# A change to a kernel

A Trainium2 kernel in raw Bass. Each change is traced through the code before it is run; then its result is given, and at the end why.

## The inputs

From the reference program:

~~~python
D_MODEL = 1024
BATCH = 1
SEQ = 512
DEPTH = 1
GRID_W = 64
CTX_LEN = 256
ATTN_HEADS = 4
ATTN_QK_DIM = 64
ATTN_V_DIM = 2 * ATTN_QK_DIM
ATTN_WIDTH = ATTN_HEADS * ATTN_V_DIM
QKV_WIDTH = 3 * ATTN_WIDTH
AXIS_DIM = ATTN_QK_DIM // 2
ROPE_THETA = 10000.0
Q_BLOCK = 128
POOL_WIDTH = D_MODEL - ATTN_WIDTH
POOL_WINDOWS = (2, 4, 8, 16)
N_POOL_GROUPS = len(POOL_WINDOWS)
POOL_GROUP = POOL_WIDTH // N_POOL_GROUPS
IN_WIDTH = QKV_WIDTH + POOL_WIDTH
N_EXPERTS = 64
TOP_K = 8
N_GROUPS = 8
TOPK_GROUPS = 4
EXPERT_DIM = 256
SHARED_DIM = 256
ROUTED_SCALE = 2.5
EXPERT_BLOCK = 256
EPS = 1e-6
kernel_name = "hybrid_diffattn_pool_moe_dit_layer"
_drawn_inputs = setup_inputs
def setup_inputs(seed: int = 0) -> dict:
    key = jax.random.key(seed)
    ks = jax.random.split(key, 32)
    f32 = jnp.float32
    L, D, E, F, FS = DEPTH, D_MODEL, N_EXPERTS, EXPERT_DIM, SHARED_DIM
    def nrm(k, shape, scale=1.0):
        return jax.random.normal(k, shape, f32) * scale
    def gain(k, shape, s=0.05):
        return 1.0 + s * jax.random.normal(k, shape, f32)
    return {
        "x": nrm(ks[0], (BATCH, SEQ, D)),
        "c": nrm(ks[1], (BATCH, D)),
        "ctx": nrm(ks[2], (BATCH, CTX_LEN, D)),
        "c_ctx": nrm(ks[3], (D,)),
        "w_ada": nrm(ks[4], (L, D, 6 * D), D ** -0.5),
        "b_ada": nrm(ks[5], (L, 6 * D), 0.01),
        "g_pre_mix": gain(ks[6], (L, D)),
        "g_post_mix": gain(ks[7], (L, D)),
        "g_pre_ffn": gain(ks[8], (L, D)),
        "g_post_ffn": gain(ks[9], (L, D)),
        "w_in": nrm(ks[10], (L, D, IN_WIDTH), D ** -0.5),
        "lambda_q1": nrm(ks[11], (L, ATTN_QK_DIM), 0.1),
        "lambda_k1": nrm(ks[12], (L, ATTN_QK_DIM), 0.1),
        "lambda_q2": nrm(ks[13], (L, ATTN_QK_DIM), 0.1),
        "lambda_k2": nrm(ks[14], (L, ATTN_QK_DIM), 0.1),
        "g_subln": gain(ks[15], (L, ATTN_V_DIM)),
        "w_pool": nrm(ks[16], (L, N_POOL_GROUPS, POOL_GROUP, POOL_GROUP), POOL_GROUP ** -0.5),
        "b_pool": nrm(ks[17], (L, POOL_WIDTH), 0.01),
        "pool_scale": gain(ks[18], (L, POOL_WIDTH), 0.1),
        "w_out": nrm(ks[19], (L, D, D), D ** -0.5),
        "w_router": nrm(ks[20], (L, D, E), D ** -0.5),
        "router_bias": nrm(ks[21], (L, E), 0.01),
        "w_e_gate": nrm(ks[22], (L, E, D, F), D ** -0.5),
        "w_e_up": nrm(ks[23], (L, E, D, F), D ** -0.5),
        "w_e_down": nrm(ks[24], (L, E, F, D), F ** -0.5),
        "w_sh_gate": nrm(ks[25], (L, D, FS), D ** -0.5),
        "w_sh_up": nrm(ks[26], (L, D, FS), D ** -0.5),
        "w_sh_down": nrm(ks[27], (L, FS, D), FS ** -0.5),
    }
def setup_inputs(seed=0):
    import zlib
    import numpy as np
    out = dict(_drawn_inputs(seed))
    spreads = {}
    factors = {}
    for name, (base, spread) in spreads.items():
        noise = np.random.default_rng([zlib.crc32(name.encode()), seed]).standard_normal(out[name].shape)
        drawn = base * np.exp(spread * noise) if base else spread * noise
        out[name] = __import__('jax').numpy.asarray(drawn.astype(out[name].dtype))
    for name, factor in factors.items():
        out[name] = (out[name] * factor).astype(out[name].dtype)
    return out
~~~

## The kernel

This version passes the check below. Parts that the changes do not touch are left out, as marked.

~~~python
from contextlib import ExitStack
import concourse.bass as bass
import numpy as np
from concourse import mybir
F32 = mybir.dt.float32
F32R = mybir.dt.float32r
I32 = mybir.dt.int32
U32 = mybir.dt.uint32
ALU = mybir.AluOpType
ACT = mybir.ActivationFunctionType
AX = mybir.AxisListType.X
P = 128
D = 1024
KD = D // P
T = 512
NT = T // P
# ... lines 17 to 20 left out
HEADS = 4
E = 64
TOPK = 8
# ... lines 24 to 28 left out
SCALE = 64 ** -0.5
# ... lines 30 to 32 left out
NE = E + 1
SUB = 64
MAXB = 128
PAIRS = MAXB // 2
# ... lines 37 to 45 left out
C_ID = 0
C_EPS = C_ID + P
FIRST = C_EPS + 1
C_TRI = FIRST
C_ONE = C_TRI + P
C_IOTA = C_ONE + P
# ... lines 52 to 54 left out
C_HALF = C_U + 1
C_LO = C_HALF + 1
C_FAC = C_LO + P
C_QUART = C_FAC + 64
NCONST = C_QUART + 1
def constants():
# ... lines 61 to 72 left out
    c[:, C_ONE:C_ONE + P] = 1.0
# ... lines 74 to 79 left out
    c[:, C_LO:C_LO + P] = (p + 1)[None]
# ... lines 81 to 89 left out
def build(nc, a, hbuf, sums, out):
    with ExitStack() as ctx:
        def sb(name, shape, dt=F32):
            return ctx.enter_context(nc.sbuf_tensor(name, shape, dt))
        def sem(name):
            return ctx.enter_context(nc.semaphore(name))
        xres = sb("xres", [P, NT, D])
        cst = sb("cst", [P, NCONST])
        rows = sb("rows", [P, 4096])
# ... lines 99 to 101 left out
        ltab = sb("ltab", [1, E], I32)
        slot_idx = sb("slot_idx", [P, PAIRS + 4], I32)
        gidx = sb("gidx", [P, 2, 4], I32)
        sidx = sb("sidx", [P, 2], I32)
        slot_w = sb("slot_w", [P, PAIRS + 4])
        xg0 = sb("xg0", [P, D])
        brow = sb("brow", [P, E])
        counts = sb("counts", [P, 5, E])
        base = nc.sbuf_base
        with ExitStack() as first:
            def sb1(name, shape, dt=F32):
                return first.enter_context(nc.sbuf_tensor(name, shape, dt))
            ring = sb1("ring", [P, 24576])
# ... lines 115 to 129 left out
        psum = ctx.enter_context(nc.psum_tensor("psum", [P, 4096], F32))
        pp = [psum[:, 1024 * i:1024 * i + 1024] for i in range(4)]
        lamv = lamtab[:, 0:256].rearrange("p (i n) -> p i n", i=4)
        tab = lamtab[0:1, 0:P + 16].bitcast(I32)
        ident = cst[:, C_ID:C_ID + P]
        ones = cst[:, C_ONE:C_ONE + P]
        w_in = ring[:, 8192:24576].rearrange("p (k n) -> p k n", k=KD)
        wa = [r.rearrange("p (k n) -> p k n", k=2)
              for r in (ring[:, 0:4096], ring[:, 4096:8192], heads[:, 0:4096], heads[:, 4096:8192])]
        ada2 = ring[:, 4096:4608]
        wrow = [ring[:, 2048 * i:2048 * i + 2048] for i in range(2)]
        part = ring[:, 4096:8192]
        grow = ring[:, 0:3072].rearrange("p (r n) -> p r n", r=3)
        ctx_in = heads[:, 8192:10240].rearrange("p (c d) -> p c d", c=NC_)
        xn = rows[:, :].rearrange("p (b k q) -> p b k q", b=4, k=KD)
        hxT = actT[:, 0:4096].rearrange("p (k t) -> p k t", k=KD)
        hcT = actT[:, 4096:6144].rearrange("p (k t) -> p k t", k=KD)
        qT = heads[:, 0:2048].rearrange("p (h t) -> p h t", h=HEADS)
        kT = heads[:, 2048:5120].rearrange("p (h t) -> p h t", h=HEADS)
        pT = heads[:, 5120:7168].rearrange("p (g t) -> p g t", g=4)
        vv = heads[:, 7168:10240].rearrange("p (c n) -> p c n", c=NKEY)
        raw = rows[:, 0:1024].rearrange("p (b t) -> p b t", b=2)
        swp = rows[:, 1024:1536]
        sumA = rows[:, 1536:1536 + TP]
        sumB = rows[:, 2064:2064 + TP]
# ... lines 155 to 161 stand in the diff
        hTt = [r.rearrange("p (k t) -> p k t", k=KD)
               for r in (rope[:, 0:1024], heads[:, 7168:8192], heads[:, 8192:9216], heads[:, 9216:10240])]
        oall = ring[:, 22528:24576].rearrange("p (t h n) -> p t h n", t=NT, h=HEADS)
        poolT = actT[:, 0:2048].rearrange("p (g t) -> p g t", g=4)
        headT = actT[:, 2048:3072].rearrange("p (b h q) -> p b h q", b=2, h=HEADS)
        arow = rows[:, :].rearrange("p (r n) -> p r n", r=4)
        w_r = actT[:, 3072:3584].rearrange("p (k e) -> p k e", k=KD)
        kept = heads[:, 6144:7168]
        sct = kept[:, 0:256].rearrange("p (c e) -> p c e", c=NT)
        selt = kept[:, 256:512].rearrange("p (c e) -> p c e", c=NT)
        rt = heads[:, 0:1280].rearrange("p (s n) -> p s n", s=5)
        m8 = heads[:, 1280:1536]
        tnb = heads[:, 1536:1792]
        lsum = actT[:, 5952:5984].rearrange("p (u s) -> p u s", s=2)
        rl = actT[:, 5984:6016].rearrange("p (u s) -> p u s", s=2)
        ratio = actT[:, 6016:6032]
        nmx = actT[:, 6032:6036].rearrange("p (b s) -> p b s", b=2)
        mx = actT[:, 6104:6108].rearrange("p (b s) -> p b s", b=2)
        gsub8 = actT[:, 6038:6039]
        wk = kept[:, 864:896]
        e8 = kept[:, 896:928]
        posm = kept[:, 512:768].rearrange("p (c e) -> p c e", c=NT)
# ... lines 184 to 192 stand in the diff
        xg = [xg0[:], xg1[:]]
        xT = xres[:, 0:2, :].rearrange("p b (k q) -> p b k q", k=KD)
        ysb = xres[:, 2:4, :]
        cur_d = rows[:, 0:2048].rearrange("p (j n) -> p j n", j=FJ)
        ysh = [rope[:, 0:1024], xres[:, 2, :], xres[:, 3, :], rows[:, 0:1024]]
        x1b = wring[:, 5 * EW:5 * EW + NT * D].rearrange("p (t n) -> p t n", t=NT)
        sg_sh = rows[:, 2048:2304]
        hmid_sh = rows[:, 2304:2560]
        hT_sh = rows[:, 2560:3072].rearrange("p (b j q) -> p b j q", b=2, j=FJ)
        sg = rows[:, 2048:2304]
        hmid = rows[:, 2304:2560]
        hTb = rows[:, 2560:2816].rearrange("p (j q) -> p j q", j=FJ)
        sc2 = vec[:, 0:16].rearrange("p (k s) -> p k s", s=2)
        c2 = vec[:, 16:32].rearrange("p (s k) -> p s k", s=2)
        gcol = vec[:, 32:40]
# ... lines 208 to 224 left out
        btab = vec[:, 176:180]
# ... lines 226 to 270 left out
        s_poolout = sem("pool_out")
# ... lines 272 to 280 left out
        s_oe = sem("attention_evacuated")
# ... lines 282 to 285 left out
        s_y = sem("out_projection")
        s_yk = sem("out_projection_kept")
        s_yrs = sem("y_rms")
        s_x1 = sem("x1_ready")
        s_hrs = sem("h_rms")
        s_h = sem("h_ready")
        s_htp = sem("h_transposed")
        s_hte0 = sem("hT_evacuated")
        s_lg = sem("router_logits")
        s_lge = sem("router_exponentials")
        s_sel = sem("selection")
        s_e8 = sem("experts_in_order")
        s_wq = sem("scores_of_selected")
        s_wkr = sem("weights_summed")
        s_sh_st = [sem(f"shared_rows_stored{i}") for i in range(NT)]
        s_rk = sem("ranks")
        s_bt = sem("block_columns")
        s_btr = sem("block_rows")
# ... lines 304 to 312 stand in the diff
        s_gt = [sem(f"gathered{i}") for i in range(2)]
        s_x1b = sem("mixed_rows_loaded")
        s_xte = sem("block_transposed")
        s_raw = sem("slot_tokens_kept")
        s_sel2 = sem("slot_tokens_by_quarter")
        s_gu = sem("gate_up")
        s_sil = sem("block_silu")
        s_hm = sem("hidden")
        s_ht = sem("hidden_transposed")
        s_hte = sem("hidden_evacuated")
        s_dn = sem("down")
        s_yev = sem("down_evacuated")
        s_scat = sem("scattered")
        s_routed = sem("all_scattered")
        s_zero = sem("zeros_ready")
# ... lines 328 to 331 left out
        s_mixed = [sem(f"mixed_rows_stored{i}") for i in range(NT)]
# ... lines 333 to 336 left out
        s_cd = sem("dve_order")
# ... lines 338 to 340 left out
        UNITS = NT * HEADS
# ... lines 342 to 345 left out
        def _(sp):
            wada = kp(a["w_ada"][0], KD)
            sp.dma_start(ctx_in, a["ctx"].rearrange("b (c p) d -> p (b c) d", p=P)).then_inc(s_ctx, 16)
            sp.dma_start(xres[:], a["x"].rearrange("b (c p) d -> p (b c) d", p=P)).then_inc(s_x, 16)
# ... lines 350 to 373 left out
            sp.dma_start(brow[:], a["router_bias"].to_broadcast([P, E])).then_inc(s_rb, 16)
# ... lines 375 to 383 left out
            def load(n):
                load_gate_up(n)
                load_down(n)
# ... lines 387 to 391 left out
                sp.sem_inc(s_wdn, 1)
            def arrived(n):
                gate_up_arrived(n)
                down_arrived(n)
            def last_gate_up_of(n):
                return sp.value_load(ltab[0:1, n - 1:n], min_val=NT + 1, max_val=PAIRS + NT)
            def last_down_of(n):
                return last_gate_up_of(n) + 1
            sp.wait_ge(s_zero, 1)
            sp.dma_start(sums[T:2 * T].rearrange("(p r) (h n) -> p (r h) n", p=P, h=2),
                         zeros.rearrange("p (a n) -> p a n", a=1).to_broadcast([P, 2 * NT, 512]))\
              .then_inc(s_sum0, 16)
            sp.wait_ge(s_adr, 8)
            sp.wait_ge(s_adre, 8)
# ... lines 406 to 419 stand in the diff
            load(3)
            sp.wait_ge(s_lg, NT)
# ... lines 422 to 428 stand in the diff
                gate_up_arrived(n - 2)
                if n > NB:
                    down_arrived(n - 3)
                if n == NB:
                    sp.wait_ge(s_gu, NT)
                else:
                    if n == NB + 1:
                        sp.wait_ge(s_tab, 1)
                    sp.wait_ge(s_gu, last_gate_up_of(n - NB))
                load_gate_up(n)
                if n == NB + 1:
                    sp.wait_ge(s_dn, NT)
                if n > NB + 1:
                    sp.wait_ge(s_dn, last_down_of(n - 1 - NB))
# ... lines 443 to 451 left out
            for t in range(ADDED, NT):
                sp.wait_ge(s_mixed[t], 16)
# ... lines 454 to 463 left out
        def _(pool):
            pool.wait_ge(s_ad2, 1)
            pool.dma_start(rope[:], a["rope"]).then_inc(s_rot, 16)
            pool.dma_start(cst[:, FIRST:], a["consts"][:, FIRST:]).then_inc(s_small, 16)
# ... lines 468 to 480 left out
                pool.tensor_tensor(part[:, 2048:], part[:, 2048:], wrow[1], ALU.add).then_inc(s_part[1], 1)
            pool.wait_ge(s_ip, 22)
            pool.memset(zeros, 0.0).then_inc(s_zero, 1)
            hrows = hbuf.rearrange("t (h n) -> (t h) n", h=4)
            def gather(p, q, set_by):
                pool.wait_ge(s_gi, set_by)
                pool.sem_inc(s_pgo, 1)
                for s in range(4):
                    pool.indirect_dma_start(xg[q][:, 256 * s:256 * s + 256], None, hrows,
                                            bass.IndirectOffsetOnAxis(gidx[:, q, s:s + 1].bitcast(U32), 0),
                                            bounds_check=4 * T - 1, oob_is_err=False).then_inc(s_gt[q], 16)
            def scatter(p, q, rows_of_pair, indices_set):
                pool.wait_ge(s_si, indices_set)
                pool.sem_inc(s_pgo, 1)
# ... lines 495 to 502 stand in the diff
                    .then_inc(s_wq, 1)
            for t in range(NT):
                score_of_selected(t)
            pool.wait_ge(s_htp, NT)
# ... lines 507 to 513 stand in the diff
            pool.wait_ge(s_sum0, 16)
            pool.wait_ge(s_adre, 8)
            scatter(-3, 0, arow[:, 3], 1)
            for t in range(NT):
                pool.wait_ge(s_sh_st[t], 16)
            nb = pool.value_load(ntab[0:1, 0:1], min_val=E, max_val=MAXB - 1)
            pairs = pool.snap((nb + 1) // 2)
            with pool.Fori(0, pairs, 2) as i:
                for q in range(2):
                    gather(i + (q + 2), q, i + (q + 2))
                    n_landed = pool.snap(i * 16 + (16 * q + 16))
                    pool.wait_ge(s_scat, n_landed)
                    scatter(i + (q - 2), q, ysb[:, q], i + (q + 1))
            turns = pool.snap((pairs + 1) // 2)
            n_landed = pool.snap(turns * 32 + 16)
# ... lines 529 to 538 left out
            for t in range(ADDED):
                pool.wait_ge(s_mixed[t], 16)
# ... lines 541 to 546 left out
        def _(act):
            order = [0]
            def then(ins):
                order[0] += 1
                ins.then_inc(s_ca, 1)
                act.wait_ge(s_ca, order[0])
            act.dma_start(c2[:, 0, :], a["c"][0].rearrange("(p k) -> p k", k=KD)).then_inc(s_c, 16)
            act.dma_start(c2[:, 1, :], a["c_ctx"].rearrange("(p k) -> p k", k=KD)).then_inc(s_c, 16)
            act.dma_start(cst[:, 0:FIRST], a["consts"][:, 0:FIRST]).then_inc(s_cst, 16)
# ... lines 556 to 559 left out
            for t in range(NC_ + NT):
# ... lines 561 to 564 left out
                src = ctx_in[:, t, :] if t < NC_ else xres[:, t - NC_, :]
                then(act.activation(actT[:, 0:D], src, ACT.Square, accum_out=ssq[:, t:t + 1]))
            act.wait_ge(s_cst, 16)
            act.activation(rstd, ssq, ACT.Sqrt, scale=1.0 / D, bias=cst[:, C_EPS:C_EPS + 1]).then_inc(s_sq, 1)
# ... lines 569 to 574 left out
            for n in range(22):
# ... lines 576 to 587 left out
                if n in HALF_ROWS:
                    k = HALF_ROWS.index(n)
                    act.wait_ge(s_wrow[1], 16 * (k + 1))
                    act.activation(wrow[1], wrow[1], ACT.Copy, scale=sc2[:, k, 0:1]).then_inc(s_pmul, 1)
# ... lines 592 to 594 left out
            def exponentials(u, s):
# ... lines 596 to 600 left out
                act.activation(e12[u % 3][:, s, :], psum[:, c0:c0 + KEYS], ACT.Exp, bias=nmx[:, u % 2, s:s + 1],
                               scale=SCALE, accum_out=lsum[:, u, s:s + 1]).then_inc(s_exp, 1)
# ... lines 603 to 608 left out
            def keep_head_rows(u):
                t, h = divmod(u, HEADS)
                act.wait_ge(s_o, u + 1)
                act.activation(oall[:, t, h, :], pp[3][:, KEYS // 2:512], ACT.Copy, scale=rl[:, u, 0:1])\
                   .then_inc(s_oe, 1)
            def head_squares(u):
                t, h = divmod(u, HEADS)
                act.wait_ge(s_oe, u + 1)
                act.activation(junk[:, (u % 2) * P:(u % 2) * P + P], oall[:, t, h, :], ACT.Square,
# ... lines 618 to 620 left out
            for k in range(UNITS + 3):
                if k >= 3:
                    keep_head_rows(k - 3)
                if 2 <= k < UNITS + 2:
                    keep_probabilities(k - 2)
                if k < UNITS:
# ... lines 627 to 630 left out
            act.wait_ge(s_osq, UNITS)
            act.activation(orst, ossq, ACT.Sqrt, scale=1.0 / P, bias=cst[:, C_EPS:C_EPS + 1]).then_inc(s_ors, 1)
            def keep_heads_turned(t):
                act.wait_ge(s_oT, t + 1)
                if t >= 2:
                    act.wait_ge(s_y, t - 1)
                act.activation(headT[:, t % 2], pp[2][:, 512 * (t % 2):512 * (t % 2) + 512]
                               .rearrange("p (h q) -> p h q", h=HEADS), ACT.Copy, scale=gsub8).then_inc(s_cat, 1)
            def y_rms(t):
                act.wait_ge(s_y, t + 1)
                then(act.activation(junk, pp[t % 2], ACT.Square, accum_out=yssq[:, t:t + 1]))
                act.activation(yrst[:, t:t + 1], yssq[:, t:t + 1], ACT.Sqrt, scale=1.0 / D,
                               bias=cst[:, C_EPS:C_EPS + 1]).then_inc(s_yrs, 1)
            def h_rms(t):
                act.wait_ge(s_x1, t + 1)
                then(act.activation(junk, xres[:, t, :], ACT.Square, accum_out=hssq[:, t:t + 1]))
                act.activation(hrst[:, t:t + 1], hssq[:, t:t + 1], ACT.Sqrt, scale=1.0 / D,
                               bias=cst[:, C_EPS:C_EPS + 1]).then_inc(s_hrs, 1)
            def keep_h_turned(t):
                act.wait_ge(s_htp, t + 1)
                act.copy(hTt[t], pp[3].rearrange("p (k t) -> p k t", k=KD)).then_inc(s_hte0, 1)
            def logit_exponentials(t):
                act.wait_ge(s_lg, t + 1)
                act.activation(rt[:, 0, t * E:(t + 1) * E], pp[3][:, 0:E], ACT.Exp, scale=-1.0).then_inc(s_lge, 1)
            def table_of(func):
                then(act.activation(vec[:, 188:189], cst[:, C_EPS:C_EPS + 1], func))
            def shared_silu(n):
                act.wait_ge(s_gu, n + 1)
                if n:
                    act.wait_ge(s_hm, n)
                act.activation(sg_sh, pp[2][:, 512 * (n % 2):512 * (n % 2) + F], ACT.Silu).then_inc(s_sil, 1)
            def shared_keep(n):
                act.wait_ge(s_ht, n + 1)
                if n >= 2:
                    act.wait_ge(s_dn, n - 1)
# ... lines 666 to 676 stand in the diff
            def copy_down(e, w0):
                act.wait_ge(s_wdn, e + 2)
                for j in range(FJ):
                    act.copy(cur_d[:, j, :], wring[:, bass.ds(w0 + j * D, D)]).then_inc(s_cdn, 1)
            def gather_index(p, q):
                act.wait_ge(s_xte, p - 1)
                act.copy(gidx[:, q, :], slot_g[:, bass.ds((p + 1) * 4, 4)]).then_inc(s_gi, 1)
            def scatter_index(p, q):
                act.copy(sidx[:, q:q + 1], slot_idx[:, bass.ds(p + 1, 1)]).then_inc(s_si, 1)
            keep_heads_turned(0)
            keep_heads_turned(1)
            y_rms(0)
            h_rms(0)
            y_rms(1)
            h_rms(1)
# ... lines 692 to 701 left out
            logit_exponentials(1)
            table_of(ACT.Sqrt)
            keep_h_turned(2)
            y_rms(3)
            h_rms(3)
            table_of(ACT.Exp)
            logit_exponentials(2)
            table_of(ACT.Silu)
            act.wait_ge(s_h, NT)
            shared_silu(0)
            keep_h_turned(3)
            table_of(ACT.Exp)
            logit_exponentials(3)
            table_of(ACT.Silu)
            shared_silu(1)
# ... lines 717 to 726 stand in the diff
            act.wait_ge(s_idx, 1)
            act.wait_ge(s_tab, 1)
            act.sem_inc(s_cdn, FJ)
            nb = act.value_load(ntab[0:1, 0:1], min_val=E, max_val=MAXB - 1)
            pairs = act.snap((nb + 1) // 2)
            for n in range(1, NT):
                act.wait_ge(s_sh_st[n], 16)
            def keep_y(n, q, scattered):
                act.wait_ge(s_dn, n)
                act.wait_ge(s_scat, scattered)
                act.copy(ysb[:, q], pp[q]).then_inc(s_yev, 1)
            with act.Fori(0, pairs, 2) as i:
                for q in range(2):
                    gather_index(i + (q + 2), q)
                    e, w0 = down_weights(i + q)
# ... lines 742 to 755 left out
            for t in range(NT):
                act.wait_ge(s_comb, t + 1)
                then(act.activation(fscr[:], acc[:, 0, t, :], ACT.Square, accum_out=fssq[:, t:t + 1]))
                act.activation(frst[:, t:t + 1], fssq[:, t:t + 1], ACT.Sqrt, scale=1.0 / D,
                               bias=cst[:, C_EPS:C_EPS + 1]).then_inc(s_frs, 1)
        @block.tensor
        def _(pe):
# ... lines 763 to 773 left out
            def turn(t):
# ... lines 775 to 777 left out
                for k in range(KD):
                    turned = pe.transpose(pp[t % 2][:, k * P:(k + 1) * P], xn[:, t % 4, k, :], ident)
# ... lines 780 to 786 left out
            for k in range(4):
                last = pe.transpose(pp[3][:, k * P:(k + 1) * P], ada2[:, k * P:(k + 1) * P], ident)
# ... lines 789 to 818 left out
            def modulation_rows():
                pe.wait_ge(s_small, 16 * NSMALL)
                pe.wait_ge(s_poolout, 4)
# ... lines 822 to 828 left out
            def scores(u):
# ... lines 830 to 832 left out
                if u == 1:
                    pe.wait_ge(s_poolout, 2)
# ... lines 835 to 846 left out
            def turn_probabilities(u):
# ... lines 848 to 852 left out
                for c in (3, 4, 5, 0, 1, 2):
                    if c == 0 and u:
                        pe.wait_ge(s_oe, u)
                    o0 = c // 3 * 512 + c % 3 * P
                    last = pe.transpose(pp[3][:, o0:o0 + P], e12[u % 3][:, 0, c * P:(c + 1) * P], ident)
# ... lines 858 to 870 left out
            def turn_heads(t):
# ... lines 872 to 876 left out
                for h in range(HEADS):
                    o0 = 512 * (t % 2) + h * P
                    last = pe.transpose(pp[2][:, o0:o0 + P], oall[:, t, h, :], ident)
                last.then_inc(s_oT, 1)
            def out_heads(t, js):
# ... lines 882 to 886 left out
                if js[-1] == HEADS - 1:
                    last.then_inc(s_y, 1)
            def turn_h(t):
# ... lines 890 to 892 left out
                else:
                    pe.wait_ge(s_oe, UNITS)
                for k in range(KD):
                    last = pe.transpose(pp[3][:, k * P:(k + 1) * P],
                                        y1[:, t % 2, k:D:KD], ident)
                last.then_inc(s_htp, 1)
            def logits(t):
# ... lines 900 to 902 left out
                for k in range(KD):
                    last = pe.matmul(pp[3][:, 0:E], hTt[t][:, k, :], w_r[:, k, :], start=(k == 0), stop=(k == KD - 1))
# ... lines 905 to 909 left out
            for k in range(1, UNITS + 2):
                if k >= 2:
                    turn_probabilities(k - 2)
                if k + 1 < UNITS:
                    scores(k + 1)
                elif k == UNITS - 1:
                    pe.wait_ge(s_exp, 2 * (UNITS - 1))
                    pe.wait_ge(s_wout, 16)
                    out_pool(0, OUT_POOL[0:2])
                else:
                    out_pool(0, OUT_POOL[2 + 3 * (k - UNITS):5 + 3 * (k - UNITS)])
# ... lines 921 to 939 left out
            turn_h(2)
            out_heads(3, (3,))
            logits(2)
            def ranks():
                pe.wait_ge(s_sel, NT)
                o = pp[3][:, 0:(NT + 1) * E].rearrange("p (c e) -> p c e", c=NT + 1)
                before = cst[:, C_TRI:C_TRI + P]
                def later(c):
                    return selt[:, c:c + 1, :].to_broadcast([P, NT - c, E])
                pe.matmul(o[:, 0, :], before, selt[:, 0, :], start=True, stop=True)
                pe.matmul(o[:, 1:, :], ones, later(0), start=True, stop=False)
                pe.matmul(o[:, 1:NT, :], before, selt[:, 1:, :], start=False, stop=False)
                for c in range(1, NT):
                    last = pe.matmul(o[:, c + 1:, :], ones, later(c), start=False, stop=(c == NT - 1))
                last.then_inc(s_rk, 1)
            def table_rows():
                pe.wait_ge(s_bt, 1)
# ... lines 957 to 964 stand in the diff
            def quarters():
                pe.wait_ge(s_raw, 1)
                for s in range(4):
                    for c in range(4):
                        last = pe.matmul(pp[2][32 * c:32 * c + 32, PAIRS * s:PAIRS * s + PAIRS],
                                         cst[:, C_ID + 32 * s:C_ID + 32 * s + 32], vraw[:, 0:PAIRS],
                                         start=True, stop=True)
                last.then_inc(s_sel2, 1)
            def shared_gate_up(n, ks):
                if n == 0:
                    pe.wait_ge(s_w, 1)
                pe.wait_ge(s_hte0, n + 1)
                if n >= 2:
                    pe.wait_ge(s_hm, n - 1)
                o = pp[2][:, 512 * (n % 2):512 * (n % 2) + 512].rearrange("p (s f) -> p s f", s=2)
                w = wring[:, 0:2 * CW].rearrange("p (s k f) -> p s k f", s=2, k=KD)
                for k in ks:
                    last = pe.matmul(o, hTt[n][:, k, :], w[:, :, k, :], start=(k == 0), stop=(k == KD - 1))
                if ks[-1] == KD - 1:
                    last.then_inc(s_gu, 1)
            def shared_hidden(n):
# ... lines 986 to 988 left out
                for j in range(FJ):
                    last = pe.transpose(pp[1][:, 512 + j * P:512 + (j + 1) * P], hmid_sh[:, j:F:FJ], ident)
                last.then_inc(s_ht, 1)
            def shared_down(n):
                pe.wait_ge(s_hte, n + 1)
                if n == 2:
                    pe.wait_ge(s_raw, 1)
                elif n:
                    pe.wait_ge(s_yev, min(n, 2))
                o = pp[3 if n == 2 else 0]
                pe.wait_ge(s_wdn, 1)
                w = wring[:, 2 * CW:3 * CW].rearrange("p (j n) -> p j n", j=FJ)
                for m in range(2):
                    for j in range(FJ):
                        last = pe.matmul(o[:, 512 * m:512 * m + 512], hT_sh[:, n % 2, j, :],
                                         w[:, j, 512 * m:512 * m + 512], start=(j == 0), stop=(j == FJ - 1))
                last.then_inc(s_dn, 1)
            def weights_of(p):
                e = pe.value_load(tab[0:1, bass.ds(p * 2 + 2, 1)], min_val=0, max_val=E - 1)
# ... lines 1008 to 1025 left out
                        for g in range(2):
                            last = pe.matmul(pp[q][SUB * g:SUB * g + SUB, 512 * m:512 * m + 512],
                                             hTb[:, j, SUB * g:SUB * g + SUB],
                                             cur_d[:, j, 512 * m:512 * m + 512] if g else
                                             wring[:, bass.ds(w0 + (2 * CW + j * D + 512 * m), 512)],
                                             start=(j == 0), stop=(j == FJ - 1))
                last.then_inc(s_dn, 1)
            def turn_hidden(q):
                for j in range(FJ):
                    last = pe.transpose(pp[3][:, 512 * q + j * P:512 * q + (j + 1) * P], hmid[:, j:F:FJ], ident)
                last.then_inc(s_ht, 1)
            shared_gate_up(0, range(KD))
            shared_gate_up(1, range(0, 2))
            turn_h(3)
            shared_gate_up(1, range(2, 4))
# ... lines 1041 to 1063 stand in the diff
            pe.wait_ge(s_tab, 1)
            nb = pe.value_load(ntab[0:1, 0:1], min_val=E, max_val=MAXB - 1)
            pairs = pe.snap((nb + 1) // 2)
            pe.wait_ge(s_yev, NT - 1)
            with pe.Fori(0, pairs, 2) as i:
                for q in range(2):
                    before = (e, w0) if q else weights_of(i - 1)
                    e, w0 = weights_of(i + q)
                    pe.wait_ge(s_hm, i + (q + NT))
                    turn_hidden(1 - q)
                    pe.wait_ge(s_xte, i + (q + 1))
                    pe.wait_ge(s_w, e + 2)
                    gate_up(i + q, q, w0)
                    pe.wait_ge(s_hte, i + (q + NT))
                    pe.wait_ge(s_yev, i + (q + NT - 1))
# ... lines 1079 to 1088 left out
        def _(dve):
            order = [0]
            def then(ins):
                order[0] += 1
                ins.then_inc(s_cd, 1)
                dve.wait_ge(s_cd, order[0])
# ... lines 1095 to 1097 left out
            for t in range(NC_ + NT):
                src = ctx_in[:, t, :] if t < NC_ else xres[:, t - NC_, :]
# ... lines 1100 to 1149 left out
            for g, w in enumerate(WINDOWS):
# ... lines 1151 to 1163 left out
                fac = cst[:, C_FAC + 16 * g:C_FAC + 16 * g + 16]
# ... lines 1165 to 1170 left out
            for g in range(4):
                dve.wait_ge(s_pm, g + 1)
                dve.tensor_scalar(poolT[:, g, :], pp[2 + g // 2][:, 512 * (g % 2):512 * (g % 2) + 512],
                                  bpool[:, g:g + 1], pscale[:, g:g + 1], ALU.add, ALU.mult).then_inc(s_poolout, 1)
            def keep_modulation_row(cc):
                dve.wait_ge(s_adr, cc + 1)
                dst = rows[:, 512 * cc:512 * cc + 512]
# ... lines 1178 to 1193 left out
            def route(t):
# ... lines 1195 to 1211 left out
                then(dve.tensor_tensor(x, gj, gi, ALU.is_equal))
                then(dve.tensor_tensor(x, x, cst[:, C_JLT:C_JLT + 64].rearrange("p (i j) -> p i j", i=8), ALU.mult))
                then(dve.tensor_tensor(x, x, y, ALU.add))
                then(dve.tensor_reduce(place, x, AX, ALU.add))
# ... lines 1216 to 1227 left out
                then(dve.tensor_tensor(msk[:, t, :], selt[:, t, :], cst[:, C_LO:C_LO + E], ALU.mult))
                then(dve.max(e8[:, t * TOPK:(t + 1) * TOPK], msk[:, t, :]))
                dve.tensor_tensor(weq[:, t], msk[:, t:t + 1, :].to_broadcast([P, TOPK, E]),
                                  e8[:, t * TOPK:(t + 1) * TOPK].rearrange("p (k a) -> p k a", a=1)
                                  .to_broadcast([P, TOPK, E]), ALU.is_equal).then_inc(s_e8, 1)
            def score_maxima(u):
# ... lines 1234 to 1237 left out
                then(dve.tensor_reduce(mx[:, u % 2], psum[:, c0:c0 + 2 * KEYS].rearrange("p (s n) -> p s n", s=2), AX, ALU.max))
# ... lines 1239 to 1250 left out
            def mix_into_x(t):
# ... lines 1252 to 1259 left out
                dve.tensor_tensor(xres[:, t, :], xres[:, t, :], y, ALU.add).then_inc(s_x1, 1)
            def expert_input(t):
                dve.wait_ge(s_hrs, t + 1)
                then(dve.reciprocal(hrst[:, t:t + 1], hrst[:, t:t + 1]))
                h = y1[:, t % 2, :]
                then(dve.scalar_tensor_tensor(h, xres[:, t, :], hrst[:, t:t + 1], arow[:, 2], ALU.mult, ALU.mult))
# ... lines 1266 to 1273 left out
            for k in range(1, UNITS + 1):
                if k >= 2:
                    difference(k - 1)
                if k + 1 < UNITS:
# ... lines 1278 to 1292 left out
            mix_into_x(0)
            expert_input(0)
            mix_into_x(1)
            expert_input(1)
            route(0)
            mix_into_x(2)
            expert_input(2)
            route(1)
            mix_into_x(3)
            expert_input(3)
            route(2)
            shared_mid(0)
            route(3)
            shared_mid(1)
            def weights_of_selected(t0, t1):
# ... lines 1308 to 1314 stand in the diff
            then(dve.tensor_scalar(cnt, cnt, MAGIC, None, ALU.add))
            then(dve.tensor_scalar(nblk, cnt, MAGIC, 1.0, ALU.subtract, ALU.max))
            then(dve.tensor_tensor_scan(cum, ones[:, 0:E], nblk, 0.0, ALU.mult, ALU.add))
            dve.tensor_scalar(done, cum, cst[:, C_U:C_U + 1], None, ALU.is_le)
            then(dve.tensor_tensor(own, cum, nblk, ALU.subtract))
            then(dve.scalar_tensor_tensor(posm, own.rearrange("p (a e) -> p a e", a=1).to_broadcast([P, NT, E]),
                                          float(SUB), pp[3][:, 0:NT * E].rearrange("p (c e) -> p c e", c=NT),
                                          ALU.mult, ALU.add))
            then(dve.scalar_tensor_tensor(posm, posm, 1.0, selt, ALU.add, ALU.mult))
            for c in range(NT):
                last = dve.max(p8[:, c * TOPK:(c + 1) * TOPK], posm[:, c, :])
            then(last)
            then(dve.tensor_scalar(sblk, p8, -(P / 2 + 0.5), 1.0 / P, ALU.add, ALU.mult))
# ... lines 1328 to 1337 stand in the diff
            then(dve.scalar_tensor_tensor(w4, w4, ROUTED_SCALE, rsum.rearrange("p (c a) -> p c a", a=1)
                                          .to_broadcast([P, NT, TOPK]), ALU.mult, ALU.mult))
            def block_table():
                then(dve.tensor_scalar(own[0:1, :], cum[0:1, :], 0.5, 0.25, ALU.mult, ALU.add))
                then(dve.tensor_scalar(own[0:1, :], own[0:1, :], MAGIC, None, ALU.add))
                then(dve.tensor_scalar(ltab[0:1, :], own[0:1, :], MAGIC, float(NT), ALU.subtract, ALU.add))
                then(dve.tensor_copy(ntab[0:1, 0:1], cum[0:1, E - 1:E]))
                dve.wait_ge(s_btr, 1)
                dve.tensor_scalar(tab[0:1, 0:2], ones[0:1, 0:2], 0.0, None, ALU.mult)
                then(dve.tensor_scalar(tab[0:1, P + 2:P + 16], ones[0:1, 0:14], float(E - 1), None, ALU.mult))
                then(dve.tensor_copy(tab[0:1, 2:P + 2], pp[3][0:1, 512:512 + P]))
                dve.sem_inc(s_tab, 1)
            def onehots(c):
                if c >= 2:
                    dve.wait_ge(s_tm, c - 1)
                def col(v, n):
                    return v[:, c * TOPK:(c + 1) * TOPK].rearrange("p (k a) -> p k a", a=1).to_broadcast([P, TOPK, n])
# ... lines 1355 to 1372 stand in the diff
            dve.tensor_scalar(slot_idx[:, 1:1 + PAIRS], vraw[:, 0:PAIRS], cst[:, C_HALF:C_HALF + 1], None, ALU.add)
            dve.tensor_copy(slot_w[:, 0:PAIRS], vraw[:, PAIRS:])
            dve.wait_ge(s_sel2, 1)
            tok = pp[2][:, 0:4 * PAIRS].rearrange("p (s b) -> p b s", s=4)
            dve.tensor_scalar(gidx[:], tok[:, 0:2, :], 4.0, cst[:, C_QUART:C_QUART + 1], ALU.mult, ALU.add)\
               .then_inc(s_gi, 1)
            n = 4 * (PAIRS + 1)
            dve.tensor_scalar(slot_g[:, n:n + 12], ident[:, 0:12], 0.0, 4 * FAR, ALU.mult, ALU.add)
# ... lines 1381 to 1386 stand in the diff
            def copy_gate_up(e, w0):
                dve.wait_ge(s_w, e + 2)
                w = wring[:, bass.ds(w0, 2 * CW)].rearrange("p (u k f) -> p u k f", u=2, k=KD)
                for k0, k1 in ((0, FIRST_KS), (FIRST_KS, KD)):
                    dve.tensor_copy(cur_g[:, :, k0:k1, :], w[:, :, k0:k1, :]).then_inc(s_cgu, 1)
            def turn_block(q, gathered):
                dve.wait_ge(s_gt[q], gathered)
                dve.transpose(xT[:, q].rearrange("p k (s r) -> p s k r", s=4),
                              xg[q].rearrange("p (s r k) -> p s k r", s=4, k=KD)).then_inc(s_xte, 1)
# ... lines 1396 to 1402 stand in the diff
            with dve.Fori(0, pairs, 2) as i:
                for q in range(2):
                    e, w0 = gate_up_weights(i + (q + 1))
                    turn_block(1 - q, i * 32 + 64 * (q + 1))
                    dve.wait_ge(s_sil, i + (q + NT + 1))
                    dve.scalar_tensor_tensor(hmid, sg, slot_w[:, bass.ds(i + q, 1)],
                                             pp[2][:, 512 * q + F:512 * q + 2 * F], ALU.mult, ALU.mult)\
                       .then_inc(s_hm, 1)
                    dve.wait_ge(s_gu, i + (q + NT + 1))
                    copy_gate_up(e, w0)
                    dve.wait_ge(s_ht, i + (q + NT + 2))
                    dve.wait_ge(s_dn, i + (q + NT + 1))
                    dve.tensor_copy(hTb, pp[3][:, 512 * q:512 * q + F].rearrange("p (j q) -> p j q", j=FJ))\
                       .then_inc(s_hte, 1)
            def add_sums(t):
# ... lines 1418 to 1456 left out
~~~

## The check

Each version is built for the chip and then run in the instruction-level simulator with its race detector on. The run must end, and the outputs must be finite and agree with the reference within bounds. A version can fail by a data race, a semaphore race, a deadlock, NaN or inf, wrong values, a read of memory that it has not written, or a refusal by the build. The simulator fills memory that was never written with NaN and refuses most reads of bytes that still belong to an earlier tile. The race detector takes semaphore waits and drains, with what follows from them, as order. Queue order serves between TensorE's matmuls and transposes, except in the row-tile case below; on another engine it does not order a compute instruction's write after an earlier compute instruction's read, whatever the distance. It also counts as data races, when nothing orders them, two engines on one PSUM bank and 32-partition quadrant, reads included; two matmuls from different row tiles of one tiling mode into one bank and quadrant; and two Pool instructions in which different Q7 cores both read or both write the same 16 partitions, the cores being counted from each operand's start partition. A wait on an engine's compute instruction covers its earlier compute instructions. Most reads of SBUF or PSUM bytes last written under another tensor's name are refused, padding included.

## Change 1, to the kernel above

~~~diff
--- before.py
+++ after.py
@@ -155,7 +155,7 @@
         wpool = rows[:, 3072:3584].rearrange("p (g e) -> p g e", g=4)
         e12 = [ring[:, c0:c0 + 2 * KEYS].rearrange("p (s n) -> p s n", s=2) for c0 in (20480, 6144, 7680)]
         aT = ring[:, 9216:10752].rearrange("p (b c q) -> p b c q", b=2, c=NKEY)
-        junk = ring[:, 10752:11776]
+        junk = xg0[:]
         zeros = ring[:, 11776:12288]
         w_out = ring[:, 12288:20480].rearrange("p (j n) -> p j n", j=KD)
         y1 = ring[:, 20480:22528].rearrange("p (b n) -> p b n", b=2)
@@ -184,9 +184,9 @@
         p8 = kept[:, 768:800]
         sblk = kept[:, 800:832]
         slo = kept[:, 832:864]
-        table_in = [xres[:, 0:2, :].rearrange("p b n -> p (b n)"), rows[:, 0:2048]]
-        pick = [r[:, 0:1024].rearrange("p (k q) -> p k q", k=TOPK) for r in table_in]
-        place2 = [r[:, 1024:2048].rearrange("p (k v b) -> p k v b", k=TOPK, v=2) for r in table_in]
+        nslo = kept[:, 928:960]
+        pick = [r.rearrange("p (k q) -> p k q", k=TOPK) for r in (xres[:, 0, :], rows[:, 0:1024], xres[:, 3, :], xg0[:])]
+        place2 = [r.rearrange("p (k v b) -> p k v b", k=TOPK, v=2) for r in (xres[:, 1, :], rows[:, 1024:2048])]
         weq = heads[:, 3072:5120].rearrange("p (c k e) -> p c k e", c=NT, k=TOPK)
         slot_g = cst[:, C_TRI:C_TRI + 4 * (PAIRS + 4)].bitcast(I32)
         vraw = rows[:, 1024:1024 + 2 * PAIRS]
@@ -304,9 +304,10 @@
         s_tab = sem("block_table")
         s_gi = sem("gather_indices_set")
         s_si = sem("scatter_indices_set")
-        s_clr = sem("first_blocks_cleared")
         s_ab = sem("slot_onehots")
         s_tm = sem("slot_table_products")
+        s_slo = sem("places_in_pair")
+        s_pick = sem("late_place_onehots")
         s_idx = sem("slot_table_kept")
         s_cgu = sem("gate_up_copied")
         s_cdn = sem("down_copied")
@@ -406,14 +407,16 @@
             load(0)
             sp.wait_ge(s_sum0, 16)
             arrived(0)
+            sp.wait_ge(s_oe, UNITS)
+            load(1)
             for t in range(NT):
+                if t == NT - 1:
+                    sp.wait_ge(s_y, NT)
+                    load(2)
                 sp.wait_ge(s_x1, t + 1)
                 sp.dma_start(out[0, t * P:(t + 1) * P, :], xres[:, t, :]).then_inc(s_mixed[t], 16)
                 sp.wait_ge(s_h, t + 1)
                 sp.dma_start(hbuf[t * P:(t + 1) * P, :], y1[:, t % 2, :]).then_inc(s_hst[t % 2], 16)
-            sp.wait_ge(s_hrs, NT)
-            load(1)
-            load(2)
             for i in range(2):
                 sp.wait_ge(s_hst[i], 16 * NT // 2)
             sp.wait_ge(s_htp, NT)
@@ -422,7 +425,7 @@
             load(4)
             for n in range(1, 3):
                 arrived(n)
-            sp.wait_ge(s_wkr, 2)
+            sp.wait_ge(s_wkr, 1)
             load(5)
             arrived(3)
             for n in range(NB, NE):
@@ -495,8 +498,6 @@
                 pool.indirect_dma_start(sums, bass.IndirectOffsetOnAxis(sidx[:, q:q + 1].bitcast(U32), 0),
                                         rows_of_pair, None, bounds_check=2 * T - 1, oob_is_err=False,
                                         compute_op=ALU.add).then_inc(s_scat, 16)
-            pool.wait_ge(s_poolout, 4)
-            pool.memset(xg[0], 0.0).then_inc(s_clr, 1)
             def score_of_selected(t):
                 pool.wait_ge(s_e8, t + 1)
                 pool.tensor_tensor(weq[:, t], weq[:, t], sct[:, t:t + 1, :].to_broadcast([P, TOPK, E]), ALU.mult)\
@@ -507,7 +508,6 @@
             for i in range(2):
                 pool.wait_ge(s_hst[i], 16 * NT // 2)
             pool.wait_ge(s_tm, NT)
-            pool.wait_ge(s_clr, 1)
             gather(0, 0, 1)
             pool.wait_ge(s_sh_st[0], 16)
             gather(1, 1, 1)
@@ -666,11 +666,23 @@
                 act.copy(hT_sh[:, n % 2], pp[1][:, 512:512 + F].rearrange("p (j q) -> p j q", j=FJ)).then_inc(s_hte, 1)
             def shared_rows(n):
                 act.wait_ge(s_dn, n + 1)
-                if n in (1, 2):
-                    act.wait_ge(s_mixed[n + 1], 16)
+                if n == 1:
+                    act.wait_ge(s_mixed[2], 16)
+                if n == 2:
+                    act.wait_ge(s_tm, NT)
                 act.copy(ysh[n], pp[3 if n == 2 else 0]).then_inc(s_yev, 1)
                 act.wait_ge(s_yev, n + 1)
                 act.dma_start(sums[n * P:(n + 1) * P, :], ysh[n]).then_inc(s_sh_st[n], 16)
+            def place_distances(c):
+                act.wait_ge(s_slo, 1)
+                if c == 2:
+                    act.wait_ge(s_mixed[3], 16)
+                for k in range(TOPK):
+                    last = act.activation(pick[c][:, k, :], cst[:, C_LO:C_LO + P], ACT.Abs,
+                                          bias=nslo[:, c * TOPK + k:c * TOPK + k + 1], scale=1.0)
+                then(last)
+            def pick_places(c):
+                act.activation(pick[c], pick[c], ACT.Relu, bias=cst[:, C_ONE:C_ONE + 1], scale=-1.0).then_inc(s_pick, 1)
             def down_weights(p):
                 e = act.value_load(tab[0:1, bass.ds(p * 2 + 3, 1)], min_val=0, max_val=E - 1)
                 return e, act.snap(((e + 1) % NB) * EW + 2 * CW)
@@ -717,10 +729,14 @@
             shared_keep(0)
             shared_silu(2)
             shared_keep(1)
+            place_distances(2)
             shared_rows(0)
-            shared_rows(1)
+            pick_places(2)
+            place_distances(3)
+            pick_places(3)
             shared_keep(2)
             shared_silu(3)
+            shared_rows(1)
             shared_keep(3)
             shared_rows(2)
             shared_rows(3)
@@ -957,8 +973,10 @@
                 pe.matmul(pp[3][0:1, 512:512 + P], btab[:, 0:1], ident, start=True, stop=True).then_inc(s_btr, 1)
             def slot_table(c):
                 pe.wait_ge(s_ab, c + 1)
+                if c >= 2:
+                    pe.wait_ge(s_pick, c - 1)
                 for k in range(TOPK):
-                    last = pe.matmul(pp[3][:, 0:2 * PAIRS], pick[c % 2][:, k, :],
+                    last = pe.matmul(pp[3][:, 0:2 * PAIRS], pick[c][:, k, :],
                                      place2[c % 2][:, k].rearrange("p v b -> p (v b)"),
                                      start=(c == 0 and k == 0), stop=(c == NT - 1 and k == TOPK - 1))
                 last.then_inc(s_tm, 1)
@@ -1041,23 +1059,23 @@
             logits(3)
             shared_gate_up(1, range(4, KD))
             shared_hidden(0)
-            shared_gate_up(2, range(0, 6))
+            shared_gate_up(2, range(0, 3))
             ranks()
-            shared_gate_up(2, range(6, KD))
+            shared_gate_up(2, range(3, KD))
             shared_hidden(1)
             shared_down(0)
-            table_rows()
-            shared_down(1)
+            shared_gate_up(3, range(0, 3))
             slot_table(0)
+            shared_gate_up(3, range(3, 4))
             shared_hidden(2)
             slot_table(1)
-            shared_gate_up(3, range(0, 2))
             slot_table(2)
-            shared_gate_up(3, range(2, 3))
+            table_rows()
             slot_table(3)
-            shared_gate_up(3, range(3, 4))
+            shared_gate_up(3, range(4, 5))
             quarters()
-            shared_gate_up(3, range(4, KD))
+            shared_gate_up(3, range(5, KD))
+            shared_down(1)
             shared_down(2)
             shared_hidden(3)
             shared_down(3)
@@ -1308,7 +1326,6 @@
                 dve.wait_ge(s_wq, t1)
                 dve.tensor_reduce(wk[:, t0 * TOPK:t1 * TOPK], weq[:, t0:t1].rearrange("p c k e -> p (c k) e"), AX,
                                   ALU.add).then_inc(s_wkr, 1)
-            weights_of_selected(0, NT - 1)
             nblk, cum, cnt, own, done = (counts[:, i, :] for i in range(5))
             dve.wait_ge(s_rk, 1)
             then(dve.tensor_scalar(cnt, pp[3][:, NT * E:(NT + 1) * E], SUB / 2 - 0.5, 1.0 / SUB, ALU.add, ALU.mult))
@@ -1328,10 +1345,9 @@
             then(dve.tensor_scalar(sblk, sblk, MAGIC, None, ALU.add))
             then(dve.tensor_scalar(sblk, sblk, MAGIC, None, ALU.subtract))
             then(dve.scalar_tensor_tensor(slo, sblk, -float(P), p8, ALU.mult, ALU.add))
-            weights_of_selected(NT - 1, NT)
-            then(dve.tensor_reduce(btab[:, 0:1], done, AX, ALU.add))
-            dve.tensor_scalar(btab[:, 0:1], btab[:, 0:1], float(E - 1), None, ALU.min).then_inc(s_bt, 1)
-            dve.wait_ge(s_wkr, 2)
+            dve.tensor_scalar(nslo, slo, -1.0, None, ALU.mult).then_inc(s_slo, 1)
+            weights_of_selected(0, NT)
+            dve.wait_ge(s_wkr, 1)
             then(dve.tensor_reduce(rsum, wk.rearrange("p (c k) -> p c k", c=NT), AX, ALU.add))
             then(dve.reciprocal(rsum, rsum))
             w4 = wk.rearrange("p (c k) -> p c k", c=NT)
@@ -1355,18 +1371,20 @@
                 def row(c0, n):
                     return cst[:, c0:c0 + n].rearrange("p (a n) -> p a n", a=1).to_broadcast([P, TOPK, n])
                 b = place2[c % 2]
-                dve.tensor_tensor(pick[c % 2], row(C_LO, P), col(slo, P), ALU.is_equal)
+                if c < 2:
+                    dve.tensor_tensor(pick[c], row(C_LO, P), col(slo, P), ALU.is_equal)
                 then(dve.tensor_tensor(b[:, :, 1, :], row(C_IOTA, PAIRS), col(sblk, PAIRS), ALU.is_equal))
                 then(dve.tensor_scalar(b[:, :, 0, :], b[:, :, 1, :], cst[:, C_TOK + c:C_TOK + c + 1], None, ALU.mult))
                 dve.tensor_tensor(b[:, :, 1, :], b[:, :, 1, :], col(wk, PAIRS), ALU.mult).then_inc(s_ab, 1)
             for t in range(2):
                 dve.wait_ge(s_mixed[t], 16)
             onehots(0)
+            onehots(1)
             shared_mid(2)
-            onehots(1)
-            block_table()
             onehots(2)
             onehots(3)
+            then(dve.tensor_reduce(btab[:, 0:1], done, AX, ALU.add))
+            dve.tensor_scalar(btab[:, 0:1], btab[:, 0:1], float(E - 1), None, ALU.min).then_inc(s_bt, 1)
             dve.wait_ge(s_tm, NT)
             then(dve.tensor_copy(vraw, pp[3][:, 0:2 * PAIRS]))
             dve.sem_inc(s_raw, 1)
@@ -1381,6 +1399,7 @@
             then(dve.tensor_scalar(slot_g[:, 4:n].rearrange("p (b s) -> p b s", s=4), tok, 4.0,
                                    cst[:, C_QUART:C_QUART + 1], ALU.mult, ALU.add))
             dve.sem_inc(s_idx, 1)
+            block_table()
             def gate_up_weights(p):
                 e = dve.value_load(tab[0:1, bass.ds(p * 2 + 3, 1)], min_val=0, max_val=E - 1)
                 return e, dve.snap(((e + 1) % NB) * EW)
@@ -1396,7 +1415,6 @@
             shared_mid(3)
             dve.wait_ge(s_gu, NT)
             copy_gate_up(*gate_up_weights(0))
-            dve.wait_ge(s_clr, 1)
             turn_block(0, 64)
             nb = dve.value_load(ntab[0:1, 0:1], min_val=E, max_val=MAXB - 1)
             pairs = dve.snap((nb + 1) // 2)
~~~

### Trace

1. Hunks in order.
- `junk` moves from ring 10752:11776 to `xg0`.
- `nslo` is added at kept 928:960. `pick` becomes four buffers: xres row 0, rows 0:1024, xres row 3 and `xg0`. `place2` keeps xres row 1 and rows 1024:2048.
- `s_clr` goes; `s_slo` and `s_pick` come.
- SP issues load(1) after `s_oe` UNITS and load(2) after `s_y` NT, and its wait on `s_wkr` drops to 1.
- Pool loses the memset of `xg[0]` and the `s_clr` wait.
- ACT gains `place_distances` and `pick_places`; `shared_rows(2)` waits `s_tm` NT; `shared_rows(1)` moves later.
- PE: `slot_table` waits `s_pick` for c>=2; `table_rows`, `shared_down(1)` and the pieces of `shared_gate_up(3)` move.
- DVE: one `weights_of_selected(0, NT)`; `nslo` is written; onehots 2 and 3 no longer write `pick`; the `btab` reduction moves after `onehots(3)`; `block_table()` moves after the `slot_g` writes.

2. Are the earlier loads safe? `x1b` and the copies use slots of `EW` columns. Allocations and the loader are left out, but 128 x 8 x 256 weights give CW 2048 and EW 6144 if F is 256. Slot 1 is then ring 6144:12288: two `e12` buffers, `aT`, the old `junk` and `zeros`. `s_oe` at UNITS follows the last `s_o`, hence PE's last reads of `e12` and `aT`; `zeros` is covered by `sp.wait_ge(s_sum0, 16)`; `junk` has left. Slot 2 is inside `w_out`, and `s_y` at NT covers its last matmul. Load order stays 1, 2, 3, 4. Nothing printed objects.

3. Does `s_wkr` still add up? One call gives one increment, and SP and DVE each wait for 1. It follows the reduction of all of `weq` (32 groups), which is what load(5) must spare. `nslo` ends at kept 960 of 1024, after `e8` at 928, with no printed overlap. Closed.

4. Is the new one-hot right? `place_distances` computes |C_LO - slo| through Abs with a [P,1] bias, which ACTIVATE accepts. C_LO holds 1 to 128 and `slo` is an integer, so Relu(1 - d) gives 1 at d=0 and 0 otherwise. `then(last)` completes all eight writes before the in-place Relu. PE waits `s_pick` 1 for c=2 and 2 for c=3. The bias column of `ones` is still 1.0, since `slot_g` is written only after `s_tm` NT.

5. Who else touches the new pick buffers?
- xres row 3 is read by the out DMA; `act.wait_ge(s_mixed[3], 16)` covers it, and `s_slo` follows DVE's last use. `ysh[2]` overwrites it after `s_tm` NT.
- `xg0` held `junk`, and `y_rms` and `h_rms` end those writes with `then`. The gather into `xg[0]` waits `s_tm` NT, after PE's last read. Rows skipped by the bounds check now hold finite 0 or 1 instead of 0, and pick[3] wrote all 1024 columns. So dropping the memset leaves no unwritten bytes.

6. Deadlock? Trips by hand:
- `s_slo` needs `ranks`, which PE issues before the rest of `shared_gate_up(2)`, so ACT's `shared_silu(2)` does not block it.
- `slot_table(0)` needs `onehots(0)`. `shared_hidden(2)` needs `shared_mid(2)`, issued after `onehots(1)`.
- `onehots(2)` waits `s_tm` 1 and `onehots(3)` waits `s_tm` 2; slot_table 0 and 1 need neither later one-hot nor `s_pick`.
- `table_rows` waits `s_bt`, set after `onehots(3)`, then slot_table(3) raises `s_tm` to 4 and DVE goes on.
- `shared_down(1)` needs `s_yev` 1 from `shared_rows(0)`, and `shared_rows(1)` needs `s_dn` 2.
No cycle appears among the printed waits.

7. What does `block_table` read in its new place? First `ones`. `slot_g` is `cst[:, C_TRI:C_TRI + 272]`, so it covers all of C_ONE, and DVE has written slot_g[4:272] by then. `tab[0:1, P + 2:P + 16] = ones * 63` therefore multiplies the bits of an int32 index, a subnormal for small integers, and gives 0 rather than 63. Those entries are blocks 128 and up. With 4096 places in blocks of 64 over 64 experts, about a hundred blocks are likely, so the loop probably never uses them. A blemish, probably harmless.

8. Second read: `then(dve.tensor_copy(tab[0:1, 2:P + 2], pp[3][0:1, 512:512 + P]))`. That is the second bank of pp[3], quadrant 0, written by `table_rows`. Who writes that bank next? `shared_down(2)` has `o = pp[3 if n == 2 else 0]` and for m=1 writes `o[:, 512:1024]` with start at j=0, so partition 0, columns 512:640 are overwritten. Is that write ordered after the copy?

9. The waits of `shared_down(2)` are printed whole: `s_hte` 3, `s_raw` 1, `s_wdn` 1.
- `s_hte` 3 is ACT's `shared_keep(2)`, which needs `s_ht` 3 from `shared_hidden(2)`, fed by `shared_mid(2)`, all before `onehots(2)` on DVE.
- `s_raw` is raised by `dve.sem_inc(s_raw, 1)` directly after the `vraw` copy.
- PE's instructions before it: `quarters` (waits `s_raw`), `shared_gate_up(3)` (`s_hm` 2), `shared_down(1)` (`s_yev` 1).

After `s_raw`, DVE still has `slot_idx`, `slot_w`, the `s_sel2` wait, `gidx`, `slot_g`, `s_idx` and four serialised operations of `block_table` before the PSUM copy. None of PE's waits is met by an increment after that copy: `s_tab` is waited only at `pe.wait_ge(s_tab, 1)`, after `shared_down(3)`. In the earlier order `block_table()` came before `onehots(2)`, hence before `s_raw`, and that wait covered it.

10. In the reverse direction DVE waits only `s_btr` 1, which says that `table_rows` ended. So PE's write and DVE's read of one bank and quadrant, even the same bytes, are unordered. The Trainium skill's PSUM page says such simultaneous access raises a collision, without arbitration. If PE goes first, `tab` would also take sums of `shared_down(2)` as expert numbers, whose value_load bounds may break later.

11. Weighing. The missing order between `shared_down(2)` and the block-row copy holds on every schedule as a matter of waits; wrong expert numbers are its consequence on the likely schedule, met later. The stale `ones` ranks far below. Loads, one-hots, `xg0` and semaphore counts close. The forecast is a data race on PSUM, pp[3] columns 512:640.

Verdict before the run: it fails with a data race (chance of passing: 5 in 100).

### Result

The version failed with a data race.

~~~text
PsumBankConflict: PSUM bank conflict (core 0): DVE READ(psum) and the earlier PE WRITE(psum) both use PSUM bank 7, partitions 0-31, and nothing orders them: the earlier instruction is PE instruction #777 and engine DVE is only synchronized with PE instructions through #766.
Prior Instruction I-3776 :  PE Matmult out=[dt.float32@psum_set+3584:[[4096, 128], [1, 512]]] in=[dt.float32@wring_set+5632:[[36864, 128], [1, 512]], dt.float32@rows_set+2688:[[4096, 128], [1, 128]]] start_tensor_calc=False stop_tensor_calc=True tile_size=(128, 128) tile_position=(0, 0)  update:S[down]++1
Current Instruction I-4987 : DVE TensorCopy wait:S[dve_order]>=237 out=[dt.int32@lamtab_set+2:[[256, 1], [1, 128]]] in=[dt.float32@psum_set+3584:[[4096, 1], [1, 128]]]  update:S[dve_order]++1
~~~

## Trying a fix

Steps 8 to 10 found it: PE #777, the m=1 half of `shared_down(2)`, writes bank 7; DVE I-4987 is `block_table()`'s `tab` copy. DVE knows PE through #766. The copy must precede `s_raw`; moving `block_table()` there also cures step 7's stale `ones`.

~~~diff
--- before.py
+++ after.py
@@ -1386,4 +1386,5 @@
             then(dve.tensor_reduce(btab[:, 0:1], done, AX, ALU.add))
             dve.tensor_scalar(btab[:, 0:1], btab[:, 0:1], float(E - 1), None, ALU.min).then_inc(s_bt, 1)
+            block_table()
             dve.wait_ge(s_tm, NT)
             then(dve.tensor_copy(vraw, pp[3][:, 0:2 * PAIRS]))
@@ -1400,5 +1401,4 @@
                                    cst[:, C_QUART:C_QUART + 1], ALU.mult, ALU.add))
             dve.sem_inc(s_idx, 1)
-            block_table()
             def gate_up_weights(p):
                 e = dve.value_load(tab[0:1, bass.ds(p * 2 + 3, 1)], min_val=0, max_val=E - 1)
~~~

`shared_down(2)` waits `s_raw`, now raised after the bank 7 copy, and `ones` is read before `slot_g` replaces it. DVE waits `s_btr` after raising `s_bt`; `table_rows` needs only earlier one-hots and `s_pick` 1, so no cycle appears. During the copy `slot_table(3)` writes bank 6, another bank. No count or space changes. The remaining risk is a second fault in the relocated loads or the loop, hidden so far by this one. Chance of passing: 86 in 100.

The patched version passed the check.

The pass confirms that the moved `block_table()` orders the bank 7 read and adds no deadlock for these inputs; it was not run on a chip. It cures the fault by giving up the place after `s_idx`: `vraw` and `s_raw` now follow the table. "The copy must precede `s_raw`" is too strong: a wait of `shared_down(2)` for `s_tab` 1 would order it too. "`table_rows` needs only earlier one-hots and `s_pick` 1" is false: it waits for `s_bt`, and `shared_hidden(2)` before it needs `shared_mid(2)`.

## Why change 1 failed

The rule, from the task's check and the Trainium skill's PSUM page: two engines on one bank and quadrant need an order.

A chip could be harmed too: the page says that colliding reads mostly return wrong data, and a PE write that lands first replaces the expert numbers.

The trace in hindsight. Steps 8 to 10 decided it. Step 9 is false in "four serialised operations of `block_table` before the PSUM copy": there are five under `then` (two on `own`, then `ltab`, `ntab` and the tail of `tab`), besides the `s_btr` wait. Step 10 is false in "DVE waits only `s_btr` 1": DVE has also waited for `s_sel2` 1, which `quarters` raises after `table_rows`. From #766 to #777 lie eleven matmuls, three of `shared_gate_up(3)`, four of `shared_down(1)` and four of `shared_down(2)`, so #766 fits the last of `quarters`. That is still before `shared_down(2)`, so the finding is unchanged.

Step 2 rested on a guessed slot layout and a left-out loader; wring 5632 agrees with its CW of 2048, and the patched version's pass settles the placement in the simulator. Step 6 lacked the left-out waits of `shared_hidden`; the pass shows no deadlock there.

Step 7's stale `ones` was real in the failing version, though the message does not report it. The patched version reads `ones` before `slot_g` replaces it, so the table's tail is 63 again.

To carry over. When a change moves a PSUM read later on its engine, list the accesses of the other engines to that bank and quadrant that should follow it, reads included, and find what orders each after the read, such as a wait at or before it in its engine's queue that is met only after the read. A semaphore that covered the old place may now be raised before the read.
